# A change to a kernel

A Trainium2 kernel in Tile for eight cores. Each change is traced through the code before it is run; then its result is given, and at the end why.

## The inputs

From the reference program:

~~~python
D_MODEL = 1024
BATCH = 1
SEQ = 1024
DEPTH = 2
N_A_LAYERS = DEPTH // 2
N_B_LAYERS = DEPTH - N_A_LAYERS
RET_HEADS = 4
RET_QK_DIM = D_MODEL // RET_HEADS
RET_V_DIM = 2 * D_MODEL // RET_HEADS
RET_CHUNK = 128
ROPE_BASE = 10000.0
SWA_HEADS = 16
SWA_KV_HEADS = 4
SWA_GROUP = SWA_HEADS // SWA_KV_HEADS
SWA_HEAD_DIM = 64
WINDOW = 128
BLOCK = WINDOW
REL_BUCKETS = 32
REL_MAX_DIST = 128
D_FF = 2816
CONV_WIDTH = 3
NORM_EPS = 1e-6
kernel_name = "yoco_retention_swa_sink_hybrid"
_drawn_inputs = setup_float32
def setup_float32(seed: int = 0) -> dict:
    key = jax.random.key(0)
    ks = jax.random.split(key, 24)
    D, F = D_MODEL, D_FF
    nrm = lambda k, shape, s: jax.random.normal(k, shape, jnp.float32) * s
    ret_in_cols = 2 * RET_HEADS * RET_QK_DIM + 2 * RET_HEADS * RET_V_DIM
    return {
        "x": nrm(ks[0], (BATCH, SEQ, D), 1.0),
        "c": nrm(ks[1], (BATCH, D), 1.0),
        "norm_g": 1.0 + nrm(ks[2], (DEPTH, 4, D), 0.05),
        "ada_w": nrm(ks[3], (DEPTH, D, 6 * D), 0.1 * D ** -0.5),
        "ada_b": nrm(ks[4], (DEPTH, 6 * D), 0.01),
        "ret_w_in": nrm(ks[5], (N_A_LAYERS, D, ret_in_cols), D ** -0.5),
        "ret_w_out": nrm(ks[6], (N_A_LAYERS, RET_HEADS * RET_V_DIM, D), (RET_HEADS * RET_V_DIM) ** -0.5),
        "kv_norm_g": 1.0 + nrm(ks[7], (D,), 0.05),
        "kv_ada_w": nrm(ks[8], (D, 2 * D), 0.1 * D ** -0.5),
        "kv_ada_b": nrm(ks[9], (2 * D,), 0.01),
        "kv_w": nrm(ks[10], (D, 2 * SWA_KV_HEADS * SWA_HEAD_DIM), D ** -0.5),
        "swa_w_q": nrm(ks[11], (N_B_LAYERS, D, SWA_HEADS * SWA_HEAD_DIM), D ** -0.5),
        "swa_w_o": nrm(ks[12], (N_B_LAYERS, SWA_HEADS * SWA_HEAD_DIM, D), (SWA_HEADS * SWA_HEAD_DIM) ** -0.5),
        "swa_sinks": nrm(ks[13], (N_B_LAYERS, SWA_HEADS), 0.5),
        "rel_bias": nrm(ks[14], (REL_BUCKETS, SWA_HEADS), 0.5),
        "ffn_w_up": nrm(ks[15], (DEPTH, D, 2 * F), D ** -0.5),
        "ffn_conv_w": nrm(ks[16], (DEPTH, CONV_WIDTH, 2 * F), CONV_WIDTH ** -0.5),
        "ffn_conv_b": nrm(ks[17], (DEPTH, 2 * F), 0.01),
        "ffn_w_down": nrm(ks[18], (DEPTH, F, D), F ** -0.5),
    }
def setup_float32(seed=0):
    import zlib
    import numpy as np
    out = dict(_drawn_inputs(seed))
    spreads = {}
    factors = {'swa_sinks': 8.0, 'ffn_conv_b': 4.106}
    for name, (base, spread) in spreads.items():
        noise = np.random.default_rng([zlib.crc32(name.encode()), seed]).standard_normal(out[name].shape)
        drawn = base * np.exp(spread * noise) if base else spread * noise
        out[name] = __import__('jax').numpy.asarray(drawn.astype(out[name].dtype))
    for name, factor in factors.items():
        out[name] = (out[name] * factor).astype(out[name].dtype)
    return out
def setup_inputs():
    return {k: jnp.asarray(v).astype(jnp.bfloat16) for k, v in setup_float32(0).items()}
~~~

## The kernel

This version passes the check below. Parts that the changes do not touch are left out, as marked.

~~~python
import heapq
import math
import einops
import numpy as np
import ml_dtypes
from concourse import mybir, bass
from concourse.libnrt import PhysicalAddress, logical_to_physical_core_id
from concourse.kernels.custom_comms.operand import DstId, remote_transfer
BF = mybir.dt.bfloat16
F32 = mybir.dt.float32
I32 = mybir.dt.int32
AF = mybir.ActivationFunctionType
OP = mybir.AluOpType
# ... lines 14 to 52 left out
            oh[32, j] = -1e30
    return oh.astype(NB)
def _peers(arm):
    me = arm.logical % 8
# ... lines 57 to 63 stand in the diff
        self._m = None
    def __getitem__(self, s):
        if not isinstance(s, tuple):
            s = (s,)
        p = s[0]
        a, b, _ = p.indices(self.pn)
        return _View(self.t, self.chain + [("get", s)], self.p0 + a, b - a, self.idx[s[1:]] if len(s) > 1 else self.idx, self.dt)
    def rearrange(self, pat, **kw):
        l, r = pat.split("->")
        q = l.strip().split(" ", 1)[1] + " -> " + r.strip().split(" ", 1)[1]
        return _View(self.t, self.chain + [("rearrange", pat, kw)], self.p0, self.pn, einops.rearrange(self.idx, q, **kw), self.dt)
    def unsqueeze(self, d):
        return _View(self.t, self.chain + [("unsqueeze", d)], self.p0, self.pn, np.expand_dims(self.idx, d - 1), self.dt)
    def broadcast_to(self, shape):
        return _View(self.t, self.chain + [("broadcast_to", shape)], self.p0, self.pn, np.broadcast_to(self.idx, shape[1:]), self.dt)
# ... lines 79 to 89 left out
    def real(self):
        a = self.t.real()[:]
        for c in self.chain:
            if c[0] == "get":
                a = a[c[1]]
            elif c[0] == "rearrange":
                a = a.rearrange(c[1], **c[2])
            elif c[0] == "unsqueeze":
                a = a.unsqueeze(c[1])
            elif c[0] == "broadcast_to":
                a = a.broadcast_to(c[1])
            else:
                a = a.bitcast(c[1])
        return a
_SEQ = {}
_FREE_ORDER = ("pT", "sb", "dg", "s", "kr")
class _Tile:
    def __init__(self, pool, shape, dt, name, tag, bufs, psum):
        self.pool, self.shape, self.dt, self.name, self.tag, self.bufs, self.psum = pool, shape, dt, name, tag, bufs, psum
        seqs = _SEQ.setdefault(id(pool), {})
        self.fsize = int(np.prod(shape[1:]))
        self._idx = np.arange(self.fsize).reshape(shape[1:])
        self.key = (id(pool), tag)
        self._r = None
        self.acc = []
        self.left = 0
        self.held = False
        self.lastpe = None
        self.seq = seqs.setdefault(tag, [0, 0])
        self.num = self.seq[0]
        self.seq[0] += 1
    def real(self):
        if self._r is None:
            self._r = self.pool.tile(list(self.shape), self.dt, name=self.name, tag=self.tag, bufs=self.bufs)
        return self._r
    def __getitem__(self, s):
        v = _View(self, [], 0, self.shape[0], self._idx, self.dt)
        if s == slice(None):
# ... lines 128 to 142 stand in the diff
        deps = set(after)
        tiles = set()
        for write, vs in ((False, ins), (True, outs)):
            for v in vs:
                t, m = v.t, v.mask()
                tiles.add(t)
                for (j, w, p0, pn, m2) in t.acc:
                    if j != i and (w or write) and p0 < v.p0 + v.pn and v.p0 < p0 + pn and j not in deps and (m & m2).any():
                        deps.add(j)
        for write, vs in ((False, ins), (True, outs)):
            for v in vs:
                v.t.acc.append((i, write, v.p0, v.pn, v.mask()))
        if eng == "PE":
            for v in outs:
                if v.t.lastpe is not None:
                    deps.add(v.t.lastpe)
                v.t.lastpe = i
        o.deps, o.succ, o.tiles = deps, [], tiles
        self.ops.append(o)
        return i
    def schedule(self):
        ops = self.ops
# ... lines 165 to 170 left out
        for i in range(len(ops) - 1, -1, -1):
            o = ops[i]
            o.prio = o.dur + o.lat + o.occ + max((ops[s].prio + (0.15 if ops[s].eng != o.eng else 0.06) for s in o.succ), default=0.0)
        for o in ops:
            o.prio += self.bonus.get(o.stage, 0.0)
        ready = {}
        engt = {}
# ... lines 178 to 184 stand in the diff
        order = []
        now = 0.0
        left = len(ops)
        heapq.heappush(events, (0.0, -1, -1))
        for o in ops:
            engt.setdefault(o.eng, 0.0)
        while left or events:
# ... lines 192 to 201 left out
            while events and events[0][0] <= now + 1e-9:
                _, k2, i2 = heapq.heappop(events)
                todo.append((k2, i2))
            for kind, i in todo:
                if kind == 1:
                    for t in ops[i].tiles:
                        t.left -= 1
# ... lines 209 to 215 stand in the diff
                best = None
                for i in ready[e]:
                    o = ops[i]
                    if best is not None and o.prio <= ops[best].prio:
                        continue
                    need = {}
                    for t in o.tiles:
                        if not t.held:
                            need[t.key] = need.get(t.key, 0) + 1
                            if slots.get(t.key, 0) + need[t.key] > t.bufs or (not t.psum and t.tag not in _FREE_ORDER and t.num > t.seq[1] + need[t.key] - 1):
                                break
                    else:
                        best = i
# ... lines 229 to 235 stand in the diff
                        t.seq[1] += 1
                        slots[t.key] = slots.get(t.key, 0) + 1
                o.start, o.end = now, now + o.dur
                engt[e] = o.end
                if o.occ:
                    d0 = max(o.end + 0.5, dma[0])
# ... lines 242 to 247 stand in the diff
                for s in o.succ:
                    q = ops[s]
                    r = o.end if e == "PE" == q.eng else o.end + o.lat + (0.15 if q.eng != e else (0.12 if e == "DVE" else 0.06))
                    q.ready = max(q.ready, r)
                    q.npred -= 1
                    if q.npred == 0:
                        heapq.heappush(events, (q.ready, 2, s))
        return order
# ... lines 256 to 261 stand in the diff
    def __getattr__(self, meth):
        eng = getattr(self.eng, meth)
        def call(*args, **kw):
            first = list(args)
            isv = lambda a: isinstance(a, _View)
            outs = [kw[k] for k in ("out", "accum_out") if isv(kw.get(k))]
            ins = [v for k, v in kw.items() if k not in ("out", "accum_out") and isv(v)]
# ... lines 269 to 273 left out
            nm = self.name
            if nm == "PE":
                mov = kw["rhs"] if "rhs" in kw else args[1]
                dur = max(mov.n if "rhs" in kw else mov.pn, 50) / 1950.0 + 0.003
            elif nm == "ACT":
                ap = sum(0.093 for k in ("scale", "bias") if isv(kw.get(k)))
                dur = (0.055 if args_psum(kw) else 0.094) + n * 0.000833 + ap
            elif nm == "POOL":
                dur = 0.1 + n * 0.00125
            else:
# ... lines 284 to 291 left out
                dur = 0.075 + n * rate / 1000 + (0.06 if any(isv(kw.get(k)) for k in ("scalar", "scalar1")) else 0)
            lat = 0.0
            if nm == "PE":
                lat = 0.06
            elif nm == "ACT":
                lat = 0.05
            def emit():
                eng(*[a.real() if isv(a) else a for a in args], **{k: (v.real() if isv(v) else v) for k, v in kw.items()})
            return self.rec.add(nm, emit, ins, outs, dur, lat, meth)
        return call
def kernel(tc, ins, outs):
    from contextlib import ExitStack
    nc = tc.nc
    out = outs[0]
    pid = nc.sync.partition_id()
    ph_ = pid // 2
    pe_ = pid % 2
# ... lines 309 to 314 stand in the diff
        def tile(self, shape, dt, name, tag=None, bufs=1):
            self.n += 1
            return _Tile(self.pool, shape, dt, name, tag or f"{name}", bufs, self.psum)
    with ExitStack() as es:
        K = Pool(es.enter_context(tc.sbuf_pool(name="k", bufs=1)))
        PS = Pool(es.enter_context(tc.psum_pool(name="ps", bufs=1)), True)
        DR = es.enter_context(tc.tile_pool(name="dr", bufs=1, space=bass.MemoryType.DRAM))
        def r2(shape, dt, name, tag=None, bufs=2):
            return K.tile(shape, dt, name, tag or name, bufs)
        def mmt():
            return PS.tile([128, 512], F32, "mm", "mm", 5)
        def mit(shape, dt=F32):
            return PS.tile(shape, dt, "mi", "mi", 2)
        def load(dst, src, nbytes=None):
# ... lines 329 to 338 left out
            return ap.rearrange("(k p) n -> p k n", p=128)
        def rows(ap):
            return ap.rearrange("(j p) -> j p", p=128)
        agb = [[K.tile([128, 8, 256], BF, f"agb{c}{f}") for f in range(2)] for c in range(2)]
# ... lines 343 to 352 stand in the diff
        ada_w = ins["ada_w"]
        wm1 = K.tile([128, 8, 256], BF, "wm1", "w4")
        load(wm1[:], kp(ada_w[0, :, bass.ds(pid * 256, 256)]))
        xr = K.tile([128, 1024], BF, "xr", "xrkT")
        for c in range(2):
            load(xr[64 * c:64 * c + 64, :], ins["x"][0, bass.ds(pid * 64 + 512 * c, 64), :])
# ... lines 359 to 361 left out
        ri = ins["ret_w_in"]
        wret = K.tile([128, 10240], BF, "wret")
        w_qk, w_v, w_g = (wret[:, 2048 * i:2048 * i + 2048].rearrange("p (k n) -> p k n", k=8) for i in range(3))
        w_ro = wret[:, 6144:8192].rearrange("p (k n) -> p k n", k=2)
        rot = wret[:, 8192:10240].rearrange("p (k n) -> p k n", k=2)
        load(w_qk, kp(ri[0, :, bass.ds(pe_ * 1024 + ph_ * 256, 256)]))
        load(w_v, kp(ri[0, :, bass.ds(pid * 256 + 2048, 256)]))
# ... lines 369 to 374 stand in the diff
        P.memset(onef[:], 1.0)
        cc_box = []
        def send(dst, src, nbytes, **kw):
            def emit():
                s = next(cc_box[1])
                d = dst.real()
                inc = cc_box[0].remote_dma_broadcast_einops(d, src.real(), remote_sem=s, **kw)
                cc_box[0].wait_inc(s, inc, acquire=[d])
# ... lines 383 to 389 left out
        def pair(dsts, src, lat):
            def emit():
                s = next(cc_box[1])
                cc = cc_box[0]
                for arm in tc.SwitchCoreId([mybir.EngineType.Pool], n=128):
                    me, ph = _peers(arm)
                    cc.remote_dma_fused([
                        remote_transfer(dst_ids=[ph[me ^ 1]], dma_engine_mask=0xff00, remote_sem=s.sem, src=src.real(), dst=dsts[me % 2].real()),
                        remote_transfer(dst_ids=[ph[me]], dma_engine_mask=0x00ff, remote_sem=s.sem, src=src.real(), dst=dsts[me % 2].real())])
                cc.wait_inc(s, 16, acquire=[d.real() for d in dsts])
            rec.add("POOL", emit, [src], list(dsts), 0.4, 0.4, "pair", occ=lat)
# ... lines 401 to 415 left out
        A.activation(out=ec[:], in_=pc[:], func=AF.Exp, scale=-1.0)
        V.tensor_scalar(out=ec[:], in0=ec[:], scalar1=1.0, scalar2=None, op0=OP.add)
        V.reciprocal(out=ec[:], in_=ec[:])
        V.tensor_tensor(out=sc[:], in0=pc[:], in1=ec[:], op=OP.mult)
# ... lines 420 to 428 left out
        V.tensor_copy(out=ms1[:], in_=pm[:])
        send(md1[:], ms1[:], 1024, repeat="R p f -> S p R f")
        xT = []
        for c in range(2):
            px = mit([128, 8, 64], BF)
            for k in range(8):
                T.transpose(px[:, k, :], xr[64 * c:64 * c + 64, k * 128:(k + 1) * 128], ident[64 * c:64 * c + 64, 64 * c:64 * c + 64])
            t = K.tile([128, 8, 64], BF, f"xT{c}")
            V.tensor_copy(out=t[:], in_=px[:])
            xT.append(t)
        vb = K.tile([128, 112], F32, "vb")
        pv = mit([128, 112], BF)
# ... lines 441 to 460 stand in the diff
                fs = slice(4 * f, 4 * f + 4)
                h = r2([128, 4, 64], BF, f"h{f}")
                if a is None:
                    V.tensor_tensor(out=h[:], in0=xT[c][:, fs, :], in1=bck(rs, 4), op=OP.mult)
                else:
                    xa = r2([128, 4, 64], BF, f"xa{f}")
                    V.tensor_tensor(out=xa[:], in0=xT[c][:, fs, :], in1=a[:, fs, :], op=OP.mult)
                    V.tensor_tensor(out=xa[:], in0=xa[:], in1=bck(rs, 4), op=OP.mult)
                    V.tensor_tensor(out=h[:], in0=xa[:], in1=sh[:, fs, :], op=OP.add)
                hsrc.append(h[:])
                allgather(agb[c][f], h[:].rearrange("p k r -> p (k r)"))
# ... lines 472 to 484 stand in the diff
            load(dst, src)
        wm2 = K.tile([128, 12288], BF, "wm2", "wbig")
        wm2v = wm2[:].rearrange("p (k n) -> p k n", k=8)
        def late_loads(stage, g):
            if stage == 0:
# ... lines 490 to 532 left out
        def load_ffn(l, src=None):
# ... lines 534 to 563 left out
        def mods2():
# ... lines 565 to 585 left out
            gv = lambda l, i: vb[:, 48 + (l * 4 + i) * 8:48 + (l * 4 + i) * 8 + 8]
# ... lines 587 to 604 left out
        vr, sg, oT = {}, {}, {}
        Rps = PS.tile([128, 2, 256], F32, "Rps")
        def ret_qk(c):
            e = []
            for t in range(2):
                ps = mmt()
# ... lines 611 to 617 stand in the diff
            t1 = r2([128, 512], BF, "rt1", bufs=1)
            t2 = r2([128, 512], BF, "rt2", bufs=1)
            V.tensor_tensor(out=q[:, 0, :], in0=e[0][:], in1=co, op=OP.mult)
            V.tensor_tensor(out=t2[:], in0=e[0][:], in1=si, op=OP.mult)
            V.tensor_tensor(out=t1[:], in0=e[1][:], in1=si, op=OP.mult)
            V.tensor_tensor(out=q[:, 1, :], in0=e[1][:], in1=co, op=OP.mult)
# ... lines 624 to 628 left out
        def ret_vg(c):
            v = r2([128, 4, 256], BF, "vrow")
            pt = mit([128, 4, 256], BF)
            for t in range(2):
                ps = mmt()
# ... lines 634 to 643 stand in the diff
        def ret_g(c):
            s = r2([128, 2, 512], BF, "sg")
            for t in range(2):
                ps = mmt()
                for k in range(8):
# ... lines 649 to 655 stand in the diff
            sg[c] = s
            if c == 0:
                late_loads(3, s[0:1, 0, 0:1])
# ... lines 659 to 667 stand in the diff
                ps = mmt()
                for t in range(2):
                    T.matmul(ps[:, 0:128], lhsT=kk[:, t, bs], rhs=q[:, t, bs], start=(t == 0), stop=(t == 1))
# ... lines 671 to 742 stand in the diff
                    T.matmul(ps[:], lhsT=w_ro[:, t, k * 128:(k + 1) * 128], rhs=o[:, t, :], start=(t == 0), stop=(t == 1))
                evac_y(c, ps, k)
        def post(c, gg):
            sqs, yg = [], []
            y = r2([128, 8, 64], BF, "yy")
            for f in range(2):
                fs = slice(4 * f, 4 * f + 4)
                t4 = r2([128, 4, 256], BF, f"t4{f}", bufs=1)
                yf = y[:, fs, :].rearrange("p k r -> p (k r)")
                V.tensor_tensor(out=t4[:], in0=a2b[c][f][:, 0:4, :], in1=a2b[c][f][:, 4:8, :], op=OP.add)
# ... lines 753 to 759 stand in the diff
            rs = rms(sqs)
            for f in range(2):
                fs = slice(4 * f, 4 * f + 4)
                V.tensor_tensor(out=g[:, fs, :], in0=g[:, fs, :], in1=bck(rs, 4), op=OP.mult)
                V.tensor_tensor(out=xT[c][:, fs, :], in0=xT[c][:, fs, :], in1=g[:, fs, :], op=OP.add)
        def ffn(l, c, halo):
            act = []
            for t in range(3):
                n = 128 if t < 2 else 96
                uc = []
                for g in range(2):
# ... lines 771 to 781 left out
                    A.activation(out=x[0:n, :], in_=ps[0:n, :], func=AF.Identity, scale=w[2], bias=w[3])
                    V.scalar_tensor_tensor(out=x[0:n, :], in0=u[0:n, 0:512], scalar=w[0], in1=x[0:n, :], op0=OP.mult, op1=OP.add)
                    V.scalar_tensor_tensor(out=x[0:n, :], in0=u[0:n, 1:513], scalar=w[1], in1=x[0:n, :], op0=OP.mult, op1=OP.add)
                    uc.append(x)
                a = r2([128, 512], BF, f"fa{t}")
                e = r2([128, 512], F32, "eb", bufs=1)
# ... lines 788 to 794 stand in the diff
                ps = mmt()
                for t, (a, n) in enumerate(act):
                    T.matmul(ps[:], lhsT=w_dn[l][0:n, t, k * 128:(k + 1) * 128], rhs=a[0:n, :], start=(t == 0), stop=(t == 2))
# ... lines 798 to 800 left out
        kqb = K.tile([128, 2], F32, "kqb")
        kT = K.tile([128, 1152], BF, "kT", "xrkT")
        qT = K.tile([128, 1024], BF, "qT")
        vv = K.tile([128, 8, 64], BF, "vv")
        def swa_prep():
# ... lines 806 to 808 left out
            bs = K.tile([128, 2, 384], BF, "bs")
# ... lines 810 to 816 left out
            def st(h):
# ... lines 818 to 831 left out
            pb = mit([128, 2])
# ... lines 833 to 837 left out
            V.tensor_scalar(out=kqb[:, 1:2], in0=pb[:, 1:2], scalar1=0.125, scalar2=None, op0=OP.mult)
            for k in range(8):
                V.tensor_scalar(out=w_kq[:, k, 0:128], in0=w_kq[:, k, 0:128], scalar1=M["akv"][:, k:k + 1], scalar2=None, op0=OP.mult)
                V.tensor_scalar(out=w_kq[:, k, 128:256], in0=w_kq[:, k, 128:256], scalar1=M["aq"][:, k:k + 1], scalar2=None, op0=OP.mult)
        def swa(c):
            ps = mmt()
# ... lines 844 to 857 stand in the diff
            A.activation(out=qT[:, 512 * c:512 * c + 512], in_=ps[:], func=AF.Identity, bias=kqb[:, 1:2], scale=0.125)
            ops = mmt()
            for bp in range(2):
# ... lines 861 to 864 left out
                pp = K.tile([128, 2, 2, 256], BF, "pp", "pp", 2)
                for h in range(2):
                    ps = mmt()
                    pv = ps[:].rearrange("p (b j) -> p b j", b=2)
                    for b in range(2):
                        gb = 4 * c + 2 * bp + b
# ... lines 871 to 884 left out
                for b in range(2):
                    gb = 4 * c + 2 * bp + b
                    h0 = 1 if gb == 0 else 0
                    pt = mit([128, 2, 2, 128], BF)
                    for h in range(2):
                        V.tensor_scalar(out=pp[:, b, h, 128 * h0:256], in0=pp[:, b, h, 128 * h0:256], scalar1=sm[:, b, h:h + 1], scalar2=None, op0=OP.mult)
# ... lines 891 to 903 stand in the diff
                evac_y(c, ps, k)
        def output(c):
            ot = mit([128, 4, 128], BF)
# ... lines 907 to 913 stand in the diff
                    o_ = out[0, 512 * c:512 * c + 512, 512 * kh + 256 * f:512 * kh + 256 * f + 256].rearrange("(R r) f -> r R f", r=64)
                    src = agb[c][f][64 * kh:64 * kh + 64, :, :]
                    rec.add("SP", lambda o_=o_, src=src: nc.sync.dma_start(out=o_, in_=src.real()), [src], [], 0.45, 1.5, "ostore", occ=0.8)
        halo = [K.tile([128, 2, 3, 2], BF, f"halo{l}") for l in range(2)]
        for l in range(2):
            P.memset(halo[l][:], 0.0)
        def st(name, f, *a):
# ... lines 921 to 946 left out
        rec.bonus = _BONUS
        order = rec.schedule()
        for t in shared:
            t.real()
        nsem = sum(1 for o in rec.ops if o.nm in ("send", "pair"))
        nc.scalar.preload_act_table_set("natural_log_exp_and_others")
        cc = es.enter_context(tc.collective(replica_groups=G, shared_outs=[t.real()[:] for t in shared], sems=nsem))
# ... lines 954 to 958 stand in the diff
~~~

## The check

Each version is built for the chip and then run in the instruction-level simulator with its race detector on. The run must end, and the outputs must be finite and agree with the reference within bounds. A version can fail by a data race, a semaphore race, a deadlock, NaN or inf, wrong values, a read of memory that it has not written, or a refusal by the build. The simulator fills memory that was never written with NaN and refuses most reads of bytes that still belong to an earlier tile. Tile gives a tile its slot at its first write; tiles of one tag take their slots in the order in which the code first writes them, while other ready work may be reordered; a deadlock over slots is found when the kernel is built.

## Change 1, to the kernel above

~~~diff
--- before.py
+++ after.py
@@ -57,7 +57,7 @@
     base = arm.logical - me
     ph = [PhysicalAddress.from_phys(logical_to_physical_core_id(base + r, arm.node_id_4, trn_type="TRN2")) for r in range(8)]
     return me, [DstId(rid=p.rid, pnc=p.pnc) for p in ph]
-_BONUS = {'f00': 3.8, 'f10': 5.0, 'gg0': 87.2, 'n00': 55.4, 'n10': -55.4, 'n20': -149.8, 'out0': -23.7, 'p00': -50.9, 'p10': 117.9, 'p20': 99.3, 'p30': 79.4, 'qk0': 53.7, 'ra0': 1.3, 'ro0': -2.8, 'sw0': 14.5, 'vv0': 4.6, 'p01': 23.7, 'ra1': 40.5, 'n01': 19.0, 'mods2': -14.3, 'out1': -71.2, 'vv1': 68.2, 'prep': 37.0, 'p11': 97.8, 'sw1': -17.7, 'p21': 47.7, 'n11': 46.3, 'ro1': 51.8, 'p31': -54.7, 'f11': -0.0, 'gg1': -11.3, 'qk1': 0.2, 'n21': 123.8, 'f01': -0.9}
+_BONUS = {'f00': 0.6, 'f10': 1.2, 'gg0': 101.7, 'n00': 89.1, 'n10': -6.3, 'n20': -127.0, 'out0': -11.6, 'p00': -40.9, 'p10': 57.1, 'p20': 105.2, 'p30': 159.0, 'qk0': 74.0, 'ra0': 1.3, 'ro0': 41.1, 'sw0': 16.6, 'vv0': 62.0, 'p01': 4.1, 'ra1': 40.1, 'n01': 4.9, 'mods2': -14.2, 'out1': -74.6, 'vv1': 82.4, 'prep': 40.7, 'p11': 88.2, 'sw1': -13.0, 'p21': 104.8, 'n11': 73.4, 'ro1': 68.6, 'p31': -66.9, 'f11': -2.0, 'gg1': -11.3, 'qk1': 0.2, 'n21': 174.0, 'f01': -2.2}
 class _View:
     def __init__(self, t, chain, p0, pn, idx, dt):
         self.t, self.chain, self.p0, self.pn, self.idx, self.dt = t, chain, p0, pn, idx, dt
@@ -128,15 +128,19 @@
             return v
         return v[s]
 class _Op:
-    __slots__ = ("eng", "emit", "ins", "outs", "dur", "lat", "deps", "succ", "prio", "npred", "start", "end", "tiles", "nm", "xdeps", "ready", "occ", "stage")
+    __slots__ = ("eng", "emit", "ins", "outs", "dur", "lat", "deps", "succ", "prio", "npred", "start", "end", "tiles", "nm", "xdeps", "ready", "occ", "stage", "alts", "seq", "cols")
 class _Rec:
     def __init__(self):
         self.ops = []
         self.stage = ""
         self.bonus = {}
+        self.dry = False
     def add(self, eng, emit, ins, outs, dur, lat=0.0, nm="", after=(), occ=0.0):
+        if self.dry:
+            return (eng, emit, ins, outs, dur, lat, nm)
         o = _Op()
         o.occ = occ
+        o.alts = None
         o.stage = self.stage
         o.eng, o.emit, o.ins, o.outs, o.dur, o.lat, o.nm = eng, emit, ins, outs, dur, lat, nm
         i = len(self.ops)
@@ -178,7 +182,8 @@
         for i, o in enumerate(ops):
             o.ready = 0.0
             if o.npred == 0:
-                ready.setdefault(o.eng, []).append(i)
+                for e in (o.alts or (o.eng,)):
+                    ready.setdefault(e, []).append(i)
         events = []
         slots = {}
         dma = [0.0]
@@ -209,7 +214,8 @@
                         if t.left == 0:
                             slots[t.key] -= 1
                 elif kind == 2:
-                    ready.setdefault(ops[i].eng, []).append(i)
+                    for e in (ops[i].alts or (ops[i].eng,)):
+                        ready.setdefault(e, []).append(i)
             for e in engt:
                 if engt[e] > now + 1e-9 or not ready.get(e):
                     continue
@@ -229,7 +235,11 @@
                 if best is None:
                     continue
                 o = ops[best]
-                ready[e].remove(best)
+                for e2 in (o.alts or (e,)):
+                    ready[e2].remove(best)
+                if o.alts:
+                    o.eng = e
+                    o.emit, o.dur, o.lat = o.alts[e]
                 for t in o.tiles:
                     if not t.held:
                         t.held = True
@@ -242,6 +252,7 @@
                     dma[0] = d0 + o.occ
                     o.end = dma[0]
                 order.append(best)
+                o.seq = len(order)
                 left -= 1
                 heapq.heappush(events, (o.end, 0, best))
                 heapq.heappush(events, (o.end + o.lat + 0.05, 1, best))
@@ -256,6 +267,50 @@
 def args_psum(kw):
     v = kw.get("in_")
     return isinstance(v, _View) and v.t.psum
+def _warm_slots(rec, order, lo, hi):
+    pe = [rec.ops[i] for i in order if rec.ops[i].eng == "PE"]
+    busy = [(o.start, o.start + o.dur) for o in pe]
+    end = max(b for _, b in busy)
+    out = []
+    tick = 3.41
+    done = [(a, (b - a) * 1950) for a, b in busy]
+    prev = lo
+    for a, b in busy + [(end, end)]:
+        t = prev + 0.1
+        while t + 0.35 < a and t < hi:
+            if t >= lo:
+                cols = sum(c for s, c in done if t - tick < s <= t) + sum(c for s, c in out if t - tick < s)
+                if cols < 3600:
+                    out.append((t, 512))
+                    t += 0.3
+                    continue
+            t += 0.2
+        prev = max(prev, b)
+    return [t for t, _ in out]
+class _Any:
+    def __init__(self, rec, v, a):
+        self.rec, self.v, self.a = rec, v, a
+    def _both(self, fv, fa):
+        n0 = len(self.rec.ops)
+        self.rec.dry = True
+        dv = fv()
+        da = fa()
+        self.rec.dry = False
+        i = self.rec.add("ACT", da[1], da[2], da[3], da[4], da[5], da[6])
+        o = self.rec.ops[i]
+        o.alts = {"DVE": (dv[1], dv[4], dv[5]), "ACT": (da[1], da[4], da[5])}
+        return i
+    def copy(self, out, in_):
+        return self._both(lambda: self.v.tensor_copy(out=out, in_=in_), lambda: self.a.activation(out=out, in_=in_, func=AF.Copy))
+    def bias(self, out, in_, b):
+        return self._both(lambda: self.v.tensor_scalar(out=out, in0=in_, scalar1=b, scalar2=None, op0=OP.add),
+                          lambda: self.a.activation(out=out, in_=in_, func=AF.Identity, bias=b))
+    def scale(self, out, in_, s):
+        return self._both(lambda: self.v.tensor_scalar(out=out, in0=in_, scalar1=s, scalar2=None, op0=OP.mult),
+                          lambda: self.a.activation(out=out, in_=in_, func=AF.Copy, scale=s))
+    def square(self, out, in_):
+        return self._both(lambda: self.v.tensor_tensor(out=out, in0=in_, in1=in_, op=OP.mult),
+                          lambda: self.a.activation(out=out, in_=in_, func=AF.Square))
 class _Eng:
     def __init__(self, rec, name, eng):
         self.rec, self.name, self.eng = rec, name, eng
@@ -309,6 +364,7 @@
     rec = _Rec()
     _SEQ.clear()
     V, A, P, T = (_Eng(rec, n, e) for n, e in (("DVE", nc.vector), ("ACT", nc.scalar), ("POOL", nc.gpsimd), ("PE", nc.tensor)))
+    X = _Any(rec, V, A)
     class Pool:
         def __init__(self, pool, psum=False):
             self.pool, self.psum, self.n = pool, psum, 0
@@ -343,10 +399,10 @@
         a2b = [[K.tile([128, 8, 256], BF, f"a2b{c}{f}") for f in range(2)] for c in range(2)]
         ysd = [[K.tile([128, 8, 4, 64], BF, f"ysd{c}{f}") for f in range(2)] for c in range(2)]
         qkr = [[ysd[c][e][:].rearrange("p s k r -> p (s k r)")[:, 0:1024].rearrange("p (t r) -> p t r", t=2) for e in range(2)] for c in range(2)]
-        stx = [K.tile([128, 2, 8], F32, f"str{c}") for c in range(2)]
+        stx = [[K.tile([128, 2, 4], F32, f"str{c}{f}") for f in range(2)] for c in range(2)]
         md1 = K.tile([128, 8, 2], F32, "md1")
         md2 = K.tile([128, 8, 12], F32, "md2")
-        shared = sum(agb + a2b + ysd, []) + stx + [md1, md2]
+        shared = sum(agb + a2b + ysd + stx, []) + [md1, md2]
         ident = const(np.eye(128, dtype=NB), "ident")
         c8 = K.tile([8, 128], BF, "c8")
         load(c8[:], ins["c"][0].rearrange("(k p) -> k p", p=128))
@@ -369,6 +425,8 @@
         hsrc = []
         ones = K.tile([128, 128], BF, "ones")
         P.memset(ones[:], 1.0)
+        wtile = K.tile([128, 512], BF, "wtile")
+        P.memset(wtile[:], 1.0)
         eps = K.tile([128, 1], F32, "eps")
         P.memset(eps[:], EPS)
         onef = K.tile([128, 1], F32, "onef")
@@ -441,20 +499,14 @@
         T.transpose(pv[:], VB[:], ident[0:112, 0:112])
         V.tensor_copy(out=vb[:], in_=pv[:])
         def expand(src, name, eng=P):
-            t = K.tile([128, 8, 64], BF, name, {"gg_f1": "a_m0", "s_f1": "s_m0"}.get(name, name))
+            t = K.tile([128, 8, 64], BF, name, {"gg_f1": "gg_m0", "s_f1": "s_f0"}.get(name, name))
             eng.tensor_copy(out=t[:], in_=src.unsqueeze(2).broadcast_to([128, 8, 64]))
             return t
-        mod0 = K.tile([128, 48], F32, "mod0")
-        V.tensor_tensor(out=mod0[:, 0:16], in0=md1[:].rearrange("p a b -> p (a b)"), in1=vb[:, 0:16], op=OP.add)
-        aM0 = K.tile([128, 8], F32, "aM0")
-        V.scalar_tensor_tensor(out=aM0[:], in0=mod0[:, 8:16], scalar=1.0, in1=vb[:, 48:56], op0=OP.add, op1=OP.mult)
-        a_m0 = expand(aM0[:], "a_m0", V)
-        s_m0 = expand(mod0[:, 0:8], "s_m0", V)
         def norm_send(c, a, sh):
             sqs = []
             for f in range(2):
                 sq = r2([128, 4, 64], BF, f"sq{f}")
-                A.activation(out=sq[:], in_=xT[c][:, 4 * f:4 * f + 4, :], func=AF.Square)
+                X.square(out=sq[:], in_=xT[c][:, 4 * f:4 * f + 4, :])
                 sqs.append(sq)
             rs = rms(sqs)
             for f in range(2):
@@ -472,13 +524,28 @@
         def hk(c, k):
             return agb[c][k // 4][:].rearrange("p r (k s) -> p r k s", k=4)[:, :, k % 4, :]
         for c in range(2):
-            norm_send(c, a_m0, s_m0)
+            norm_send(c, None, None)
         gate(w_g[0:1, 0, 0:1], hsrc[1][0:1, 0, 0:1])
         load(w_g, kp(ri[0, :, bass.ds(pid * 256 + 4096, 256)]))
         caus = const(np.triu(np.ones((128, 128), NB)), "caus")
         rot_d = nc.inline_tensor(_rot_tables(), name="rot")
         gate(rot[0:1, 0, 0:1], hsrc[1][0:1, 0, 0:1])
         load(rot, rot_d[bass.ds(pid, 1), :, :, :].rearrange("o p a b -> p (o a) b"))
+        mod0 = K.tile([128, 48], F32, "mod0")
+        V.tensor_tensor(out=mod0[:, 0:16], in0=md1[:].rearrange("p a b -> p (a b)"), in1=vb[:, 0:16], op=OP.add)
+        aM0 = K.tile([128, 8], F32, "aM0")
+        V.scalar_tensor_tensor(out=aM0[:], in0=mod0[:, 8:16], scalar=1.0, in1=vb[:, 48:56], op0=OP.add, op1=OP.mult)
+        sh0 = K.tile([128, 8], BF, "sh0")
+        V.tensor_copy(out=sh0[:], in_=mod0[:, 0:8])
+        rbias = K.tile([128, 6], F32, "rbias")
+        for i, w in enumerate((w_qk, w_v, w_g)):
+            pb = mit([128, 2])
+            for t in range(2):
+                for k in range(8):
+                    T.matmul(pb[:, t:t + 1], lhsT=w[:, k, t * 128:(t + 1) * 128], rhs=sh0[:, k:k + 1], start=(k == 0), stop=(k == 7))
+            V.tensor_copy(out=rbias[:, 2 * i:2 * i + 2], in_=pb[:])
+            for k in range(8):
+                X.scale(out=w[:, k, :], in_=w[:, k, :], s=aM0[:, k:k + 1])
         def gload(dst, src, g):
             sl = tuple([slice(0, 1)] + [0] * (dst.idx.ndim - 1) + [slice(0, 1)])
             gate(dst[sl], g)
@@ -611,7 +678,7 @@
                 for k in range(8):
                     T.matmul(ps[:], lhsT=w_qk[:, k, t * 128:(t + 1) * 128], rhs=hk(c, k), start=(k == 0), stop=(k == 7))
                 u = r2([128, 512], BF, f"qe{t}")
-                A.activation(out=u[:], in_=ps[:], func=AF.Copy)
+                X.bias(out=u[:], in_=ps[:], b=rbias[:, t:t + 1])
                 e.append(u)
             q = r2([128, 2, 512], BF, "qrot")
             co, si = rot[:, 0, 512 * c:512 * c + 512], rot[:, 1, 512 * c:512 * c + 512]
@@ -634,10 +701,10 @@
                 for k in range(8):
                     T.matmul(ps[:], lhsT=w_v[:, k, t * 128:(t + 1) * 128], rhs=hk(c, k), start=(k == 0), stop=(k == 7))
                 u = r2([128, 512], BF, f"qe{t}")
-                A.activation(out=u[:], in_=ps[:], func=AF.Copy)
+                X.bias(out=u[:], in_=ps[:], b=rbias[:, 2 + t:3 + t])
                 for b in range(4):
                     T.transpose(pt[:, b, t * 128:(t + 1) * 128], u[:, 128 * b:128 * b + 128], ident[:])
-            A.activation(out=v[:], in_=pt[:], func=AF.Copy)
+            X.copy(out=v[:], in_=pt[:])
             vr[c] = v
             if c == 0:
                 late_loads(2, v[0:1, 0, 0:1])
@@ -649,7 +716,7 @@
                     T.matmul(ps[:], lhsT=w_g[:, k, t * 128:(t + 1) * 128], rhs=hk(c, k), start=(k == 0), stop=(k == 7))
                 gc = r2([128, 512], BF, "gc")
                 e = r2([128, 512], F32, "eb", bufs=1)
-                V.tensor_scalar(out=gc[:], in0=ps[:], scalar1=-40.0, scalar2=None, op0=OP.max)
+                V.tensor_scalar(out=gc[:], in0=ps[:], scalar1=rbias[:, 4 + t:5 + t], scalar2=-40.0, op0=OP.add, op1=OP.max)
                 sg_ = r2([128, 512], BF, "sgm")
                 sigmoid(sg_[:], gc[:], None, e[:])
                 V.tensor_tensor(out=s[:, t, :], in0=gc[:], in1=sg_[:], op=OP.mult)
@@ -659,9 +726,9 @@
         RbP = [None]
         def ret_attn(c):
             q, kk = qkr[c]
-            op_ = [mmt(), mmt()]
             o = r2([128, 2, 512], BF, "oT")
             o2 = r2([128, 2, 512], BF, "o2", bufs=1)
+            oT[c] = o
             for b in range(4):
                 bs = slice(128 * b, 128 * b + 128)
                 gb = c * 4 + b
@@ -671,72 +738,75 @@
                 s = r2([128, 128], BF, "s", bufs=8)
                 V.tensor_tensor(out=s[:], in0=ps[:, 0:128], in1=caus[:], op=OP.mult)
                 Rb = RbP[0]
+                po = mmt()[:, 0:256].rearrange("p (d r) -> p d r", d=2)
                 for d in range(2):
                     ds_ = slice(128 * d, 128 * d + 128)
-                    T.matmul(op_[d][:, bs], lhsT=vr[c][:, b, ds_], rhs=s[:], start=True, stop=(gb == 0))
+                    T.matmul(po[:, d, :], lhsT=vr[c][:, b, ds_], rhs=s[:], start=True, stop=(gb == 0))
                     if gb:
                         for t in range(2):
-                            T.matmul(op_[d][:, bs], lhsT=Rb[:, t, ds_], rhs=q[:, t, bs], start=False, stop=(t == 1))
+                            T.matmul(po[:, d, :], lhsT=Rb[:, t, ds_], rhs=q[:, t, bs], start=False, stop=(t == 1))
                 if gb < 7:
                     pk = mit([128, 256], BF)
                     for t in range(2):
                         T.transpose(pk[:, 128 * t:128 * t + 128], kk[:, t, bs], ident[:])
                     kr = r2([128, 256], BF, "kr", bufs=7)
-                    A.activation(out=kr[:], in_=pk[:], func=AF.Copy)
+                    X.copy(out=kr[:], in_=pk[:])
                     for t in range(2):
                         T.matmul(Rps[:, t, :], lhsT=kr[:, 128 * t:128 * t + 128], rhs=vr[c][:, b, :], start=(gb == 0 and t == 0),
                                  stop=(gb == 6), skip_group_check=True)
                     Rb = r2([128, 2, 256], BF, "Rb")
-                    V.tensor_copy(out=Rb[:], in_=Rps[:])
+                    X.copy(out=Rb[:], in_=Rps[:])
                     RbP[0] = Rb
-                for d in range(2):
-                    A.activation(out=o[:, d, bs], in_=op_[d][:, bs], func=AF.Copy)
-                V.tensor_tensor(out=o2[:, :, bs], in0=o[:, :, bs], in1=o[:, :, bs], op=OP.mult)
-            st = mit([128, 4, 2])
-            for b in range(4):
-                bs = slice(128 * b, 128 * b + 128)
-                for i, src in enumerate((o, o2)):
-                    for d in range(2):
-                        T.matmul(st[:, b, i:i + 1], lhsT=src[:, d, bs], rhs=ones[:, 0:1], start=(d == 0), stop=(d == 1))
-            ss = r2([128, 8], F32, "ss")
-            V.tensor_copy(out=ss[:], in_=st[:].rearrange("p a b -> p (a b)"))
-            pair([stx[c][:, e, :] for e in range(2)], ss[:], 0.03)
-            V.tensor_tensor(out=o[:], in0=o[:], in1=sg[c][:], op=OP.mult)
-            oT[c] = o
+                X.copy(out=o[:, :, bs], in_=po)
+                X.square(out=o2[:, :, bs], in_=o[:, :, bs])
+                if b % 2:
+                    hf = b // 2
+                    hs = slice(256 * hf, 256 * hf + 256)
+                    st = mit([128, 2, 2])
+                    for b2 in range(2):
+                        bs2 = slice(256 * hf + 128 * b2, 256 * hf + 128 * b2 + 128)
+                        for i, src in enumerate((o, o2)):
+                            for d in range(2):
+                                T.matmul(st[:, i, b2:b2 + 1], lhsT=src[:, d, bs2], rhs=ones[:, 0:1], start=(d == 0), stop=(d == 1))
+                    ss = r2([128, 4], F32, "ss", bufs=4)
+                    V.tensor_copy(out=ss[:], in_=st[:].rearrange("p a b -> p (a b)"))
+                    pair([stx[c][hf][:, e, :] for e in range(2)], ss[:], 0.03)
+                    V.tensor_tensor(out=o[:, :, hs], in0=o[:, :, hs], in1=sg[c][:, :, hs], op=OP.mult)
         def evac_y(c, ps, k):
             dst = ysd[c][k // 4][:, :, k % 4, :]
             src = ps[:].rearrange("p (s r) -> p s r", s=8)
-            A.activation(out=dst, in_=src, func=AF.Copy)
+            X.copy(out=dst, in_=src)
             if k % 4 == 3:
                 alltoall(a2b[c][k // 4], ysd[c][k // 4][:].rearrange("p s k r -> p s (k r)"))
         def ret_out(c):
-            S = r2([128, 4, 2], F32, "S")
-            V.tensor_tensor(out=S[:].rearrange("p a b -> p (a b)"), in0=stx[c][:, 0, :], in1=stx[c][:, 1, :], op=OP.add)
-            V.tensor_scalar(out=S[:], in0=S[:], scalar1=1.0 / 512, scalar2=None, op0=OP.mult)
-            v = r2([128, 4], F32, "gv")
-            V.tensor_tensor(out=v[:], in0=S[:, :, 0], in1=S[:, :, 0], op=OP.mult)
-            V.tensor_tensor(out=v[:], in0=S[:, :, 1], in1=v[:], op=OP.subtract)
-            V.tensor_scalar(out=v[:], in0=v[:], scalar1=0.0, scalar2=None, op0=OP.max)
-            y = r2([128, 4], F32, "gy")
-            A.activation(out=y[:], in_=v[:], func=AF.Ln, bias=eps[:])
-            A.activation(out=y[:], in_=y[:], func=AF.Exp, scale=-0.5)
-            nm = r2([128, 4], F32, "nm")
-            V.scalar_tensor_tensor(out=nm[:], in0=S[:, :, 0], scalar=-1.0, in1=y[:], op0=OP.mult, op1=OP.mult)
-            pr, pn = mmt(), mmt()
-            for src, pp in ((y, pr), (nm, pn)):
-                for b in range(4):
-                    d = r2([128, 128], BF, "dg", bufs=4)
-                    V.tensor_scalar(out=d[:], in0=ident[:], scalar1=src[:, b:b + 1], scalar2=None, op0=OP.mult)
-                    T.matmul(pp[:, 128 * b:128 * b + 128], lhsT=ones[:], rhs=d[:], start=True, stop=True)
-            rb_ = r2([128, 512], BF, "rbb", bufs=1)
-            nb_ = r2([128, 512], BF, "nbb", bufs=1)
-            A.activation(out=rb_[:], in_=pr[:], func=AF.Copy)
-            A.activation(out=nb_[:], in_=pn[:], func=AF.Copy)
             o = oT[c]
-            for d in range(2):
-                V.tensor_tensor(out=o[:, d, :], in0=o[:, d, :], in1=rb_[:], op=OP.mult)
-                V.tensor_tensor(out=sg[c][:, d, :], in0=sg[c][:, d, :], in1=nb_[:], op=OP.mult)
-                V.tensor_tensor(out=o[:, d, :], in0=o[:, d, :], in1=sg[c][:, d, :], op=OP.add)
+            for hf in range(2):
+                hs = slice(256 * hf, 256 * hf + 256)
+                S = r2([128, 2, 2], F32, "S")
+                V.tensor_tensor(out=S[:].rearrange("p a b -> p (a b)"), in0=stx[c][hf][:, 0, :], in1=stx[c][hf][:, 1, :], op=OP.add)
+                nmu = r2([128, 2], F32, "nmu")
+                V.tensor_scalar(out=nmu[:], in0=S[:, 0, :], scalar1=-1.0 / 512, scalar2=None, op0=OP.mult)
+                v = r2([128, 2], F32, "gv")
+                V.tensor_tensor(out=v[:], in0=nmu[:], in1=nmu[:], op=OP.mult)
+                V.scalar_tensor_tensor(out=v[:], in0=S[:, 1, :], scalar=1.0 / 512, in1=v[:], op0=OP.mult, op1=OP.subtract)
+                V.tensor_scalar(out=v[:], in0=v[:], scalar1=0.0, scalar2=None, op0=OP.max)
+                y = r2([128, 2], F32, "gy")
+                A.activation(out=y[:], in_=v[:], func=AF.Ln, bias=eps[:])
+                A.activation(out=y[:], in_=y[:], func=AF.Exp, scale=-0.5)
+                nm = r2([128, 2], F32, "nm")
+                V.tensor_tensor(out=nm[:], in0=nmu[:], in1=y[:], op=OP.mult)
+                pr = mmt()[:].rearrange("p (i r) -> p i r", i=2)
+                for i, src in enumerate((y, nm)):
+                    for b in range(2):
+                        d = r2([128, 128], BF, "dg", bufs=4)
+                        V.tensor_scalar(out=d[:], in0=ident[:], scalar1=src[:, b:b + 1], scalar2=None, op0=OP.mult)
+                        T.matmul(pr[:, i, 128 * b:128 * b + 128], lhsT=ones[:], rhs=d[:], start=True, stop=True)
+                rn = r2([128, 2, 256], BF, "rn")
+                X.copy(out=rn[:], in_=pr)
+                bc = lambda i: rn[:, i, :].unsqueeze(1).broadcast_to([128, 2, 256])
+                V.tensor_tensor(out=o[:, :, hs], in0=o[:, :, hs], in1=bc(0), op=OP.mult)
+                V.tensor_tensor(out=sg[c][:, :, hs], in0=sg[c][:, :, hs], in1=bc(1), op=OP.mult)
+                V.tensor_tensor(out=o[:, :, hs], in0=o[:, :, hs], in1=sg[c][:, :, hs], op=OP.add)
             for k in range(8):
                 ps = mmt()
                 for t in range(2):
@@ -753,7 +823,7 @@
                 V.tensor_tensor(out=t4[:, 0:2, :], in0=t4[:, 0:2, :], in1=t4[:, 2:4, :], op=OP.add)
                 V.tensor_tensor(out=yf, in0=t4[:, 0, :], in1=t4[:, 1, :], op=OP.add)
                 sq = r2([128, 4, 64], BF, f"sq{f}")
-                A.activation(out=sq[:], in_=y[:, fs, :], func=AF.Square)
+                X.square(out=sq[:], in_=y[:, fs, :])
                 sqs.append(sq)
             g = r2([128, 8, 64], BF, "yg")
             V.tensor_tensor(out=g[:], in0=y[:], in1=gg[:], op=OP.mult)
@@ -788,7 +858,7 @@
                 sg_ = r2([128, 512], BF, "sgm")
                 V.tensor_scalar(out=uc[0][0:n, :], in0=uc[0][0:n, :], scalar1=-40.0, scalar2=None, op0=OP.max)
                 sigmoid(sg_[0:n, :], uc[0][0:n, :], None, e[0:n, :])
-                V.tensor_tensor(out=a[0:n, :], in0=uc[0][0:n, :], in1=uc[1][0:n, :], op=OP.mult)
+                P.tensor_tensor(out=a[0:n, :], in0=uc[0][0:n, :], in1=uc[1][0:n, :], op=OP.mult)
                 V.tensor_tensor(out=a[0:n, :], in0=a[0:n, :], in1=sg_[0:n, :], op=OP.mult)
                 act.append((a, n))
             for k in range(8):
@@ -844,14 +914,14 @@
             for k in range(8):
                 T.matmul(ps[:], lhsT=w_kq[:, k, 0:128], rhs=hk(c, k), start=(k == 0), stop=(k == 7))
             kv = r2([128, 512], BF, "kv", "fa0")
-            A.activation(out=kv[:], in_=ps[:], func=AF.Identity, bias=kqb[:, 0:1])
+            X.bias(out=kv[:], in_=ps[:], b=kqb[:, 0:1])
             pd = mmt()
             T.matmul(pd[:], lhsT=dup[0:64, :], rhs=kv[0:64, :], start=True, stop=True)
-            A.activation(out=kT[:, 128 + 512 * c:640 + 512 * c], in_=pd[:], func=AF.Copy)
+            X.copy(out=kT[:, 128 + 512 * c:640 + 512 * c], in_=pd[:])
             pt = mit([128, 4, 64], BF)
             for b in range(4):
                 T.transpose(pt[:, b, :], kv[64:128, 128 * b:128 * b + 128], ident[64:128, 64:128])
-            V.tensor_copy(out=vv[:, 4 * c:4 * c + 4, :], in_=pt[:])
+            X.copy(out=vv[:, 4 * c:4 * c + 4, :], in_=pt[:])
             ps = mmt()
             for k in range(8):
                 T.matmul(ps[:], lhsT=w_kq[:, k, 128:256], rhs=hk(c, k), start=(k == 0), stop=(k == 7))
@@ -891,13 +961,13 @@
                         for f in range(h0, 2):
                             T.transpose(pt[:, h, f, :], pp[:, b, h, 128 * f:128 * f + 128], ident[:])
                     pT = r2([128, 2, 2, 128], BF, "pT")
-                    A.activation(out=pT[:, :, h0:2, :], in_=pt[:, :, h0:2, :], func=AF.Copy)
+                    X.copy(out=pT[:, :, h0:2, :], in_=pt[:, :, h0:2, :])
                     for h in range(2):
                         for f in range(h0, 2):
                             T.matmul(ops[64 * h:64 * h + 64, 256 * bp + 128 * b:256 * bp + 128 * b + 128], lhsT=vv[:, gb - 1 + f, :], rhs=pT[:, h, f, :],
                                      start=(f == h0), stop=(f == 1))
             oo = r2([128, 512], BF, "oo", "sgm")
-            A.activation(out=oo[:], in_=ops[:], func=AF.Copy)
+            X.copy(out=oo[:], in_=ops[:])
             for k in range(8):
                 ps = mmt()
                 T.matmul(ps[:], lhsT=w_so[:, k * 128:(k + 1) * 128], rhs=oo[:], start=True, stop=True)
@@ -907,7 +977,7 @@
             for k in range(8):
                 T.transpose(ot[64 * (k // 4):64 * (k // 4) + 64, k % 4, :], xT[c][:, k, :], ident[:])
             ob = r2([128, 512], BF, "ob", "yg")
-            A.activation(out=ob[:], in_=ot[:].rearrange("p a b -> p (a b)"), func=AF.Copy)
+            X.copy(out=ob[:], in_=ot[:].rearrange("p a b -> p (a b)"))
             for f in range(2):
                 allgather(agb[c][f], ob[:, 256 * f:256 * f + 256])
                 for kh in range(2):
@@ -954,5 +1024,17 @@
         cc_box += [cc, iter(cc.sems)]
         ET = mybir.EngineType
         with nc.allow_low_precision(reason="bf16 activations"), tc.manual_schedule(engines={ET.PE, ET.Activation, ET.DVE, ET.Pool, ET.SP}):
-            for i in order:
-                rec.ops[i].emit()
+            rp = [o for o in rec.ops if Rps in o.tiles]
+            r0, r1 = min(o.start for o in rp), max(o.end for o in rp)
+            items = [(rec.ops[i].start, 1, n, rec.ops[i].emit) for n, i in enumerate(order)]
+            t0 = max(o.end for o in rec.ops if (ones in o.tiles or wtile in o.tiles) and o.eng == "POOL") + 0.3
+            dumm = {}
+            def warm(w):
+                if w not in dumm:
+                    dumm[w] = PS.pool.tile([128, 512], F32, name=f"warm{w}", tag="Rps", bufs=1)
+                nc.tensor.matmul(dumm[w][:], lhsT=ones.real()[:], rhs=wtile.real()[:], start=True, stop=True)
+            for w, lo, hi in ((0, t0, r0 - 0.5), (1, r1 + 0.5, 1e9)):
+                for n, t in enumerate(_warm_slots(rec, order, lo, hi)):
+                    items.append((t, 0, n, lambda w=w: warm(w)))
+            for it in sorted(items, key=lambda x: x[:3]):
+                it[3]()
~~~

### Trace

1. The hunks, in order.
   - `_BONUS`: priorities only.
   - `_Op`/`_Rec`: new `alts`, `seq` and a `dry` mode. `schedule` queues an op with `alts` on both engines.
   - New `_warm_slots` and `_Any`; new `X`.
   - `stx` becomes four [128,2,4] F32 tiles, all in `shared`.
   - New `wtile` (1 KiB per partition).
   - `expand` maps `gg_f1` and `s_f1` to tags `gg_m0` and `s_f0`. The tiles `a_m0` and `s_m0` go.
   - Layer 0 calls `norm_send(c, None, None)`. `aM0` is folded into the three weights and the shift into `rbias`.
   - `ret_qk`, `ret_vg` and `ret_g` add `rbias`.
   - `ret_attn` uses one `po` per block and half statistics; `ret_out` works in halves.
   - Many copies go through `X`. One FFN multiply moves to `P`.
   - Dummy matmuls under PSUM tag `Rps` are merged into emission.

2. Scheduler alternatives. Can an op be emitted twice or be left in a ready list? It enters both lists, and `for e2 in (o.alts or (e,)): ready[e2].remove(best)` takes it from both. `o.emit, o.dur, o.lat = o.alts[e]` then fixes one emitter. In `_both` the two dry calls return seven-item tuples, and only one `add` registers an op. Both alternatives have the same ins and outs, so the dependencies hold for either. Since `order` is appended as `now` advances, a producer is emitted before its consumer, and Tile generates the semaphores for whichever engine was chosen.

3. Legality of the `X` forms. DVE and ACT both read PSUM, bf16 included, and every `X` output is SBUF, `o`, `Rb`, `kr`, `pT`, `ysd` and `w` among them. `square` on DVE reads one SBUF tensor twice, so the two inputs start in the same quadrant. `scale` on ACT gives a [128,1] F32 pointer; the Trainium skill's ScalarE page lists scale and bias as immediates or per-partition pointers. `P.tensor_tensor` writes `a` from `uc[0]` and `uc[1]`; the DVE `scalar_tensor_tensor` lines write those as `x`. The allocation of `x` is in left-out lines.

4. Layer-0 algebra. Before, h = x·rs·a + s. Now h = x·rs, and W is scaled by a. For `w_qk`, t=0, k runs 0 to 7 into `pb[:,0:1]`, then t=1 into `pb[:,1:2]`. The second start clears the bank's bits, but column 0 is finished and its data stays. The `X.scale` lines overwrite `w[:, k, :]` after the matmuls that read it, through the WAR edge. `rbias` columns are 0–1 for qk, 2–3 for v and 4–5 for g, and the readers use `t`, `2+t` and `4+t`. The outputs have features on partitions, so a per-partition bias is right. `w_g` is loaded by the lines above the loop, so it is written before it is read. `gc` becomes max(ps+bias, -40), which is the old value.

5. Does an early `agb` send lose a handshake? Layer 0's allgather used to follow the receipt of `md1`. The first `md1` send itself needs no earlier receive, and both destinations are in `shared_outs`, made real before the collective opens. Nothing local writes `agb` before that. Each send takes its own semaphore with `next(cc_box[1])`, and `nsem` counts the six `pair` ops. Later reuse of `agb[c]` still follows an all-to-all whose producers have read q, k, v and g.

6. Attention block. `po` is 256 F32 columns, half a bank. At gb=0, d=0 is one matmul with start and stop. At gb=3, d=0 is one start plus two accumulating matmuls; d=1 then starts and clears bits. Could d=1 run inside d=0's group? `lastpe` chains PE writes to a tile, so d=0 is complete. At gb=7 the `Rps` update is skipped, as `gb < 7` says.

7. Statistics. For b=1, hf=0 covers columns 0–255; for b=3, hf=1 covers 256–511. `st[:, i, b2]` flattens to sums 0–1 and squares 2–3, and `ss` [128,4] goes into `stx[c][hf][:, e, :]`, also [128,4]. There are four `pair` calls for the statistics and four destinations, each received once. `S[:,0,:]` is the sum; `nmu` = -sum/512; v = sq/512 - mu²; `nm` = -mu·y. These equal the old terms. The in-place `o*sg` follows the matmuls and the square that read `o`.

8. `ret_out`. `pr` takes four separate single-matmul groups, [i,b], filling 512 columns. `rn` copies all of them. `bc(0)` is [128,256] unsqueezed and broadcast to [128,2,256], matching `o[:, :, hs]`. The result is o·sg·y + sg·nm for both halves.

9. Dummy matmuls. Do they add a ninth bank? `mm` 5, `mi` 2 and tag `Rps` 1 make 8; `warm0` and `warm1` use tag `Rps` with bufs 1, and each is 2 KiB, like `Rps` itself. Can `warm0` meet live `Rps`? Its slots end before `r0 - 0.5`, and `Rps` is first written at `r0`, with `start=(gb == 0 and t == 0)` clearing the bits that the dummies set. t=1 then overwrites its clear columns. `warm1` begins after `r1 + 0.5`, beyond the last `Rb` copy, since `r1` takes the maximum `end` of all ops on `Rps`. Slot order is therefore warm0, Rps, warm1. The wait before `warm1` names a copy whose PE producers stand earlier in the queue, so no cycle forms. `ones` and `wtile` are memset before `t0`. Nothing reads the dummy banks.

10. Loop end and space. In `_warm_slots` each branch advances t, and `busy` is finite. SBUF loses `a_m0`/`s_m0` (2 KiB) and `rbb`/`nbb` (2 KiB), and gains `rn` (2 KiB) and `wtile` (1 KiB), plus small tiles. There is no growth worth summing.

11. The new tags. Can `gg_f1` overwrite `gg_m0` early? A shared bufs=1 slot is handed over only after the old tile's accessors, and the scheduler tests `slots.get(t.key, 0) + need[t.key] > t.bufs`, so the Pool copy is placed after release. The calls that create these tiles are left out; the printed lines show no cycle.

12. Weighing. No certain fault appears. The riskiest new access is the dummy write into the bank of `Rps`; the bounds `r0 - 0.5` and `r1 + 0.5`, with the shared tag, close it. Residual risk lies in the unseen creation order of the shared tags and in the builder's view of never-read PSUM tiles. The forecast is a pass.

Verdict before the run: it passes the check (chance of passing: 80 in 100).

### Result

The version passed the check.

## Why change 1 passed

A near version read memory that it had not written, or went out of bounds:

~~~text
concourse.bass_interp.WorkerFailure: Worker process crashed during simulation: 1 (exit code 1), 3 (exit code 1), 4 (exit code 1), 5 (exit code 1), 6 (exit code 1), 7 (exit code 1), 8 (exit code 1)
Worker 1 raised RuntimeError: Attempt to read data for sbuf tensor wtile_142 (id: 30) accessed memory that's uninitialized
(The other workers' errors are in this exception's `raised`, and on stderr.)
~~~

From that version to this one:

~~~diff
--- before.py
+++ after.py
@@ -58,5 +58,5 @@
     ph = [PhysicalAddress.from_phys(logical_to_physical_core_id(base + r, arm.node_id_4, trn_type="TRN2")) for r in range(8)]
     return me, [DstId(rid=p.rid, pnc=p.pnc) for p in ph]
-_BONUS = {'f00': 3.8, 'f10': 5.0, 'gg0': 87.2, 'n00': 55.4, 'n10': -55.4, 'n20': -149.8, 'out0': -23.7, 'p00': -50.9, 'p10': 117.9, 'p20': 99.3, 'p30': 79.4, 'qk0': 53.7, 'ra0': 1.3, 'ro0': -2.8, 'sw0': 14.5, 'vv0': 4.6, 'p01': 23.7, 'ra1': 40.5, 'n01': 19.0, 'mods2': -14.3, 'out1': -71.2, 'vv1': 68.2, 'prep': 37.0, 'p11': 97.8, 'sw1': -17.7, 'p21': 47.7, 'n11': 46.3, 'ro1': 51.8, 'p31': -54.7, 'f11': -0.0, 'gg1': -11.3, 'qk1': 0.2, 'n21': 123.8, 'f01': -0.9}
+_BONUS = {'f00': 0.6, 'f10': 1.2, 'gg0': 101.7, 'n00': 89.1, 'n10': -6.3, 'n20': -127.0, 'out0': -11.6, 'p00': -40.9, 'p10': 57.1, 'p20': 105.2, 'p30': 159.0, 'qk0': 74.0, 'ra0': 1.3, 'ro0': 41.1, 'sw0': 16.6, 'vv0': 62.0, 'p01': 4.1, 'ra1': 40.1, 'n01': 4.9, 'mods2': -14.2, 'out1': -74.6, 'vv1': 82.4, 'prep': 40.7, 'p11': 88.2, 'sw1': -13.0, 'p21': 104.8, 'n11': 73.4, 'ro1': 68.6, 'p31': -66.9, 'f11': -2.0, 'gg1': -11.3, 'qk1': 0.2, 'n21': 174.0, 'f01': -2.2}
 class _View:
     def __init__(self, t, chain, p0, pn, idx, dt):
@@ -1028,6 +1028,5 @@
             r0, r1 = min(o.start for o in rp), max(o.end for o in rp)
             items = [(rec.ops[i].start, 1, n, rec.ops[i].emit) for n, i in enumerate(order)]
-            wsrc = [o for o in rec.ops if wm1 in o.tiles and o.eng == "SP"][0]
-            t0 = max(o.end for o in rec.ops if ones in o.tiles and o.eng == "POOL") + 0.3
+            t0 = max(o.end for o in rec.ops if (ones in o.tiles or wtile in o.tiles) and o.eng == "POOL") + 0.3
             dumm = {}
             def warm(w):
~~~

The place where it could most easily have broken is the first dummy matmul. `warm` is called from the merged emission list and not through `rec.add`, so the scheduler holds no dependency from `P.memset(wtile[:], 1.0)` to `nc.tensor.matmul(dumm[w][:], lhsT=ones.real()[:], rhs=wtile.real()[:], start=True, stop=True)`. Tile orders a reader behind a writer only if the writer is emitted first, and emission follows the sort on time. The line that keeps it right is `t0 = max(o.end for o in rec.ops if (ones in o.tiles or wtile in o.tiles) and o.eng == "POOL") + 0.3`. It puts every dummy of the first group later than both memsets, since `_warm_slots` appends a time only where `t >= lo`. The second group takes `r1 + 0.5` as its `lo`, which is later still whenever the first group is not empty.

The near version took the maximum over Pool ops on `ones` alone. Its message names `wtile_142` as uninitialized on read: a dummy was emitted ahead of the memset of `wtile`. `ones` was covered there, which fits its absence from the message.

The differing lines are that `t0` line, the unused `wsrc` and the `_BONUS` values. The priorities move the planned times, but only the new `t0` makes the first group wait for both memsets whatever the priorities are. No run of the new priorities with the old `t0` is shown. The rule comes from the emission code and the message.

On a chip. No chip run of this version is shown, and a pass in the simulator leaves that open.

The trace in hindsight. The forecast was right, but the deciding place was passed over. Step 9 only mentions that "`ones` and `wtile` are memset before `t0`"; the words are true, yet it does not quote the `t0` line or say that the dummies bypass `rec.add`. Step 12 names the bank of `Rps` as the riskiest access, while the run of the near version points at `wtile`.

Recounted: `mm` 5, `mi` 2 and `Rps` 1 are 8 banks; there are six `pair` calls, four of them for the statistics; `rbias` has 6 columns. Step 11 and part of step 3 rested on left-out lines, the calls that create `gg_f1` and `s_f1` and the allocation of `x`. The pass settles the slot order of those tags and the never-read dummy tiles for the build and the simulator.

To carry over. Where instructions are merged into a recorded schedule by planned time and not through its dependency tracking, check for each operand that its writer's planned time bounds the insertion from below.
